# A change to a kernel

A Trainium2 kernel in Tile. Each change is traced through the code before it is run; then its result is given, and at the end why.

## The reference

~~~python
import math
import jax, jax.numpy as jnp
from jax import lax
import numpy as np
D_MODEL = 1024
BATCH = 1
SEQ = 512
DEPTH = 1
CHUNK = 64
LEFT_CHUNKS = 8
BAND = LEFT_CHUNKS + 1
N_HEADS = 16
HEAD_DIM = 64
D_ATTN = N_HEADS * HEAD_DIM
MAX_REL = 128
D_RNN = D_MODEL
N_RG_BLOCKS = 16
RG_BLOCK = D_RNN // N_RG_BLOCKS
CONV_W = 4
RG_C = 8.0
D_FF = ((8 * D_MODEL // 3 + 255) // 256) * 256
IN_COLS = 3 * D_ATTN + 2 * D_RNN + 2 * D_MODEL
EPS = 1e-6
NEG_INF = -1e30
kernel_name = "hybrid_chunked_attn_rglru_gated_block"
def rmsnorm(x, g):
    xf = x.astype(jnp.float32)
    var = jnp.mean(xf * xf, axis=-1, keepdims=True)
    return (xf * lax.rsqrt(var + EPS) * g.astype(jnp.float32)).astype(x.dtype)
def rel_bias_band(table):
    i = jnp.arange(CHUNK)[:, None]
    m = jnp.arange(BAND * CHUNK)[None, :]
    dist = i - m + LEFT_CHUNKS * CHUNK
    idx = jnp.clip(dist, -MAX_REL, MAX_REL) + MAX_REL
    return table[:, idx]
def chunked_band_attention(q, k, v, rel_table):
    B, S, _ = q.shape
    nc = S // CHUNK
    q = q.reshape(B, nc, CHUNK, N_HEADS, HEAD_DIM)
    k = k.reshape(B, nc, CHUNK, N_HEADS, HEAD_DIM)
    v = v.reshape(B, nc, CHUNK, N_HEADS, HEAD_DIM)
    pad = jnp.zeros((B, LEFT_CHUNKS, CHUNK, N_HEADS, HEAD_DIM), k.dtype)
    kp = jnp.concatenate([pad, k], axis=1)
    vp = jnp.concatenate([pad, v], axis=1)
    kb = jnp.concatenate([kp[:, j:j + nc] for j in range(BAND)], axis=2)
    vb = jnp.concatenate([vp[:, j:j + nc] for j in range(BAND)], axis=2)
    scale = 1.0 / math.sqrt(HEAD_DIM)
    s = jnp.einsum('bnqhd,bnkhd->bhnqk', q, kb).astype(jnp.float32) * scale
    s = s + rel_bias_band(rel_table).astype(jnp.float32)[None, :, None, :, :]
    key_chunk = jnp.arange(nc)[:, None] - LEFT_CHUNKS + (jnp.arange(BAND * CHUNK)[None, :] // CHUNK)
    valid = key_chunk >= 0
    s = jnp.where(valid[None, None, :, None, :], s, NEG_INF)
    p = jax.nn.softmax(s, axis=-1).astype(v.dtype)
    o = jnp.einsum('bhnqk,bnkhd->bnqhd', p, vb)
    return o.reshape(B, S, D_ATTN)
def causal_depthwise_conv(x, w, b):
    S = x.shape[1]
    xp = jnp.pad(x, ((0, 0), (CONV_W - 1, 0), (0, 0)))
    y = sum(xp[:, j:j + S] * w[j] for j in range(CONV_W))
    return y + b
def rg_lru(x, w_r, b_r, w_i, b_i, lam):
    B, S, D = x.shape
    xb = x.reshape(B, S, N_RG_BLOCKS, RG_BLOCK)
    r = jax.nn.sigmoid(jnp.einsum('bsnd,nde->bsne', xb, w_r).reshape(B, S, D) + b_r)
    i = jax.nn.sigmoid(jnp.einsum('bsnd,nde->bsne', xb, w_i).reshape(B, S, D) + b_i)
    log_a = -RG_C * r.astype(jnp.float32) * jax.nn.softplus(-lam.astype(jnp.float32))
    a = jnp.exp(log_a)
    mult = jnp.sqrt(-jnp.expm1(2.0 * log_a))
    bx = mult * (i * x).astype(jnp.float32)
    def combine(left, right):
        a1, b1 = left
        a2, b2 = right
        return a1 * a2, a2 * b1 + b2
    _, h = lax.associative_scan(combine, (a, bx), axis=1)
    return h.astype(x.dtype)
def setup_inputs(seed: int = 0) -> dict:
    key = jax.random.key(seed)
    ks = jax.random.split(key, 20)
    L = DEPTH
    def nrm(k, shape, fan_in):
        return jax.random.normal(k, shape, jnp.float32) * (fan_in ** -0.5)
    x = jax.random.normal(ks[0], (BATCH, SEQ, D_MODEL), jnp.float32)
    norm_mix_g = 1.0 + 0.05 * jax.random.normal(ks[1], (L, D_MODEL), jnp.float32)
    w_in = nrm(ks[2], (L, D_MODEL, IN_COLS), D_MODEL)
    b_merge = 0.01 * jax.random.normal(ks[3], (L, 2 * D_MODEL), jnp.float32)
    rel_table = 0.5 * jax.random.normal(ks[4], (L, N_HEADS, 2 * MAX_REL + 1), jnp.float32)
    w_attn_out = nrm(ks[5], (L, D_ATTN, D_MODEL), D_ATTN)
    conv_w = nrm(ks[6], (L, CONV_W, D_RNN), CONV_W)
    conv_b = 0.01 * jax.random.normal(ks[7], (L, D_RNN), jnp.float32)
    w_rg_r = nrm(ks[8], (L, N_RG_BLOCKS, RG_BLOCK, RG_BLOCK), RG_BLOCK)
    b_rg_r = 0.01 * jax.random.normal(ks[9], (L, D_RNN), jnp.float32)
    w_rg_i = nrm(ks[10], (L, N_RG_BLOCKS, RG_BLOCK, RG_BLOCK), RG_BLOCK)
    b_rg_i = 0.01 * jax.random.normal(ks[11], (L, D_RNN), jnp.float32)
    u = jax.random.uniform(ks[12], (L, D_RNN), jnp.float32, 0.9, 0.999)
    a0 = u ** (1.0 / RG_C)
    rg_lambda = jnp.log(a0) - jnp.log1p(-a0)
    w_rnn_out = nrm(ks[13], (L, D_RNN, D_MODEL), D_RNN)
    w_o = nrm(ks[14], (L, D_MODEL, D_MODEL), D_MODEL)
    norm_ffn_g = 1.0 + 0.05 * jax.random.normal(ks[15], (L, D_MODEL), jnp.float32)
    w_ffn_in = nrm(ks[16], (L, D_MODEL, 2 * D_FF), D_MODEL)
    w_ffn_out = nrm(ks[17], (L, D_FF, D_MODEL), D_FF)
    final_norm_g = 1.0 + 0.05 * jax.random.normal(ks[18], (D_MODEL,), jnp.float32)
    return {"x": x, "norm_mix_g": norm_mix_g, "w_in": w_in, "b_merge": b_merge,
            "rel_table": rel_table, "w_attn_out": w_attn_out, "conv_w": conv_w,
            "conv_b": conv_b, "w_rg_r": w_rg_r, "b_rg_r": b_rg_r, "w_rg_i": w_rg_i,
            "b_rg_i": b_rg_i, "rg_lambda": rg_lambda, "w_rnn_out": w_rnn_out, "w_o": w_o,
            "norm_ffn_g": norm_ffn_g, "w_ffn_in": w_ffn_in, "w_ffn_out": w_ffn_out,
            "final_norm_g": final_norm_g}
def reference(x, norm_mix_g, w_in, b_merge, rel_table, w_attn_out, conv_w, conv_b,
              w_rg_r, b_rg_r, w_rg_i, b_rg_i, rg_lambda, w_rnn_out, w_o,
              norm_ffn_g, w_ffn_in, w_ffn_out, final_norm_g):
    h = x
    splits = [D_ATTN, 2 * D_ATTN, 3 * D_ATTN, 3 * D_ATTN + D_RNN,
              3 * D_ATTN + 2 * D_RNN, 3 * D_ATTN + 2 * D_RNN + D_MODEL]
    for l in range(DEPTH):
        xn = rmsnorm(h, norm_mix_g[l])
        u = jnp.einsum('bsd,de->bse', xn, w_in[l])
        q, k, v, xr, gr, ga, gb = jnp.split(u, splits, axis=-1)
        ya = chunked_band_attention(q, k, v, rel_table[l]) @ w_attn_out[l]
        xc = causal_depthwise_conv(xr, conv_w[l], conv_b[l])
        hr = rg_lru(xc, w_rg_r[l], b_rg_r[l], w_rg_i[l], b_rg_i[l], rg_lambda[l])
        yb = (hr * jax.nn.gelu(gr)) @ w_rnn_out[l]
        gates = jax.nn.sigmoid(jnp.concatenate([ga, gb], axis=-1) + b_merge[l])
        g_a, g_b = jnp.split(gates, 2, axis=-1)
        h = h + (g_a * ya + g_b * yb) @ w_o[l]
        hn = rmsnorm(h, norm_ffn_g[l])
        gu = hn @ w_ffn_in[l]
        g, up = jnp.split(gu, 2, axis=-1)
        h = h + (jax.nn.silu(g) * up) @ w_ffn_out[l]
    return rmsnorm(h, final_norm_g)
_drawn_inputs = setup_inputs
def setup_inputs(seed=0):
    import zlib
    import numpy as np
    out = dict(_drawn_inputs(seed))
    spreads = {}
    factors = {'norm_mix_g': 2.9,
     'b_merge': 25.827,
     'conv_b': 3.199,
     'b_rg_r': 38.212,
     'b_rg_i': 34.542,
     'norm_ffn_g': 4.39}
    for name, (base, spread) in spreads.items():
        noise = np.random.default_rng([zlib.crc32(name.encode()), seed]).standard_normal(out[name].shape)
        drawn = base * np.exp(spread * noise) if base else spread * noise
        out[name] = __import__('jax').numpy.asarray(drawn.astype(out[name].dtype))
    for name, factor in factors.items():
        out[name] = (out[name] * factor).astype(out[name].dtype)
    return out
~~~

## The kernel

This version passes the check below. Parts that the changes do not touch are left out, as marked.

~~~python
from contextlib import ExitStack
import concourse.bass as bass
import concourse.tile as tile
from concourse import mybir
from concourse._compat import with_exitstack
from concourse.masks import make_identity
F32 = mybir.dt.float32
F32R = mybir.dt.float32r
AF = mybir.ActivationFunctionType
ALU = mybir.AluOpType
PSUM = bass.MemoryType.PSUM
P = 128
D = 1024
S = 512
# ... lines 15 to 28 left out
CW = 256
# ... lines 30 to 32 left out
def block_kernel(ctx: ExitStack, tc: tile.TileContext, x, norm_mix_g, w_in, b_merge, rel_table,
                 w_attn_out, conv_w, conv_b, w_rg_r, b_rg_r, w_rg_i, b_rg_i, rg_lambda,
                 w_rnn_out, w_o, norm_ffn_g, w_ffn_in, w_ffn_out, final_norm_g, out):
    nc = tc.nc
    pe, dve, act, pool, sp = nc.tensor, nc.vector, nc.scalar, nc.gpsimd, nc.sync
    def pool_of(name, bufs=1, side="left"):
        return tc.tile_pool(name=name, bufs=bufs, side=side, reuse_waits="tile")
    def opened(name, bufs=1, side="left"):
# ... lines 41 to 46 left out
    wp = ctx.enter_context(pool_of("wp", 2))
    tg_ = ctx.enter_context(pool_of("tg", 2))
# ... lines 49 to 56 left out
    def f(ap):
        return ap.bitcast(F32)
# ... lines 59 to 64 left out
    def split(hi, lo, src):
        act.activation(hi, src, AF.Copy)
        dve.tensor_sub(lo, src, f(hi))
    def split_pair(o, src):
        split(o[:, 0], o[:, 1], src)
    def cols(src, col, width=CW):
# ... lines 71 to 73 left out
    def plan(name, *parts, rows=0, kts=KT):
        index[name] = len(chunks)
        chunks.append((name, parts, rows, kts))
# ... lines 77 to 85 left out
    v_kinds = ("w11", "t1", "t2", "w22", "t3", "w21", "t4")
# ... lines 87 to 90 left out
    for kind in v_kinds:
# ... lines 92 to 98 left out
    o_kinds = ("w11", "w21", "t1", "t2", "w22", "t3", "t4")
    for kind in o_kinds:
        plan(f"o_{kind}")
    f_units = [f"f{w}{n}" for n in range(3) for w in "gu"]
    f_first = ("w11", "w21", "t4", "t1", "t2", "w22", "t3")
    for unit in f_units:
        for kind in f_first if unit == f_units[0] else v_kinds:
            plan(f"{unit}_{kind}")
    plain, paired = list(range(N_PLAIN)), list(range(N_PLAIN, FT // 2))
    def plan_out(cc, i):
        plan(f"fo{cc}_{i}", cols(w_ffn_out, cc * S, S), rows=2 * i * P, kts=2)
    def plan_block(kind, i):
        plan(f"{kind}_{i}", rows=2 * i * P)
# ... lines 112 to 117 left out
    for kind in ("t3b", "t4"):
# ... lines 119 to 123 left out
    whole, every = slice(0, CW), slice(0, S)
    raws = {}
    extra = {}
    def load(name, k):
        _, parts, rows, kts = chunks[index[name]]
        wide = sum(width for *_, width in parts)
        n = min(4 * CW // wide, kts - k)
        at = rows + k * P
        raw = wp.tile([P, n, wide], F32, tag="raw", bufs=3, name=f"raw_{name}_{k}")
        to = 0
        for src, col, width in parts:
            sp.dma_start(out=raw[:, :, to:to + width],
                         in_=src[at:at + n * P, col:col + width].rearrange("(k p) e -> p k e", p=P))
            to += width
        raws[name, k] = raw
    barrier = ["o_w11"]
    spare = [None]
    out_count = [0]
    out_room = [None]
    def out_home(name):
        n = out_count[0] = out_count[0] + 1
        pl, bufs = (wp, 4) if n % 7 in (1, 2, 3, 4) else (out_room[0], 3)
        return pl.tile([P, 2, 2, S], F32R, tag="whl", bufs=bufs, name=f"whl_{name}")
    lows = []
    def high_first(hi, lo, src):
        act.activation(hi, src, AF.Copy)
        lows.append(lambda: dve.tensor_sub(lo, src, f(hi)))
    def low_parts(n=0):
# ... lines 152 to 175 stand in the diff
        if kind == "t4":
            hl = spare[0].tile([P, 2, S], F32R, tag="act", bufs=13, name=f"whl_{name}")
        else:
            hl = out_home(name)
        if kind == "t4":
            if i not in t4_raw:
                raw = wp.tile([P, 2, S], F32, tag="raw", bufs=3, name=f"raw_{name}")
                for n, i_ in enumerate(paired[i - paired[0]:][:2]):
                    sp.dma_start(out=raw[:, n], in_=out_kept[i_][1, :, 0:S])
                    t4_raw[i_] = raw[:, n]
            raw = t4_raw[i]
        else:
            raw = wp.tile([P, 2, S], F32, tag="raw", bufs=3, name=f"raw_{name}")
        if kind == "t12":
            sp.dma_start(out=raw[:], in_=out_kept[i][:, :, S:].rearrange("c p n -> p c n"))
        elif kind == "t3b":
            sp.dma_start(out=raw[:, 0], in_=out_kept[i][0, :, 0:S])
            sp.dma_start(out=raw[:, 1], in_=w_ffn_out[rows + P:rows + 2 * P, S:])
        else:
            low_parts()
            high_first(hl[:, 0], hl[:, 1], raw)
            return lambda part, k, at=every: hl[:, part, at]
        low_parts()
        high_first(hl[:, 0], hl[:, 1], raw[:])
        return lambda part, k, at=every: hl[:, part, k, at]
    v_t1, v_t2 = [], []
    def v_raw(kind, kh, half, u):
        raw = wp.tile([P, 2, S], F32, tag="raw", bufs=3, name=f"raw_v_{kind}_{kh}{half}{u}")
        at = kh * S + u * CW
        for n, gr in enumerate(v_groups[half]):
            sp.dma_start(out=raw[:, :, n * CW:(n + 1) * CW],
                         in_=w_in[at:at + CW, C_V + gr * CW:C_V + (gr + 1) * CW].rearrange("(k p) e -> p k e", p=P))
        return raw[:]
    def v_weight_sums(u):
        b11, b12, b22 = v_raw("t", 0, 0, u), v_raw("t", 0, 1, u), v_raw("t", 1, 1, u)
        t1, t2 = (aw.tile([P, 2, S], F32, tag="v", bufs=4, name=f"v_t{n}_{u}")[:] for n in (1, 2))
        dve.tensor_sub(t1, b12, b11)
        dve.tensor_sub(t2, b22, t1)
        v_t1.append(t1)
        v_t2.append(t2)
    def v_weights(kind):
        hl = [wp.tile([P, 2, 2, S], F32R, tag="whl", bufs=4, name=f"whl_v_{kind}_{u}") for u in range(2)]
        for u in range(2):
            if kind == "t1":
                src = v_t1[u]
            elif kind in ("t2", "t4"):
                src = v_t2[u]
            elif kind == "t3":
                src = v_raw(kind, 0, 0, u)
                tc.keep_in_program_order(dve.tensor_sub(src, v_t2[u], src))
            else:
                src = v_raw(kind, int(kind[1]) - 1, int(kind[2]) - 1, u)
                if kind == "w21":
# ... lines 229 to 233 left out
    def kept_block(dst, w, kh, half, u):
        at = kh * S + u * CW
        sp.dma_start(out=dst, in_={"o": w_o, "f": w_ffn_in}[w][at:at + CW, half * S:half * S + S].rearrange("(k p) e -> p k e", p=P))
    def sums_kept(pl, w, u):
        tiles = [pl.tile([P, 2, S], F32R, tag=f"b{n}", name=f"{w}_b{n}_{u}")[:] for n in range(4)]
        b11, b12, b21, b22 = (f(b) for b in tiles)
        for n, b in enumerate((b11, b12, b21, b22)):
# ... lines 241 to 245 left out
        for n, b in ((1, b12), (2, b22), (3, b11)):
            if (w, n) in kept_sums:
                sp.dma_start(out=kept_sums[w, n][u], in_=b.rearrange("p k e -> p (k e)"))
        for n, hi, lo in ((3, tiles[1], tiles[0]), (4, tiles[3], tiles[2])):
            if (w, n) not in kept_parts:
                continue
            act.activation(hi, f(lo), AF.Copy)
            dve.tensor_sub(lo, f(lo), f(hi))
            for part, o in enumerate((hi, lo)):
                sp.dma_start(out=kept_parts[w, n][u][:, part * D:(part + 1) * D], in_=f(o).rearrange("p k e -> p (k e)"))
    o_room = []
    def kept_weights(w, kind):
        if (w, kind) == ("f", "t4"):
            hl = [[sums_room.tile([P, 2, S], F32R, tag=f"t{1 + u}{part}", bufs=1, name=f"whl_f_t4_{u}{part}") for part in range(2)]
                  for u in range(2)]
            for u in range(2):
                for part in range(2):
                    ins = sp.dma_start(out=f(hl[u][part][:]).rearrange("p k e -> p (k e)"), in_=kept_parts[w, 4][u][:, part * D:(part + 1) * D])
# ... lines 264 to 266 left out
        pl, bufs = (o_room[0], 2) if w == "o" and kind in ("w11", "t2", "t4") else (wp, 4)
        hl = [pl.tile([P, 2, 2, S], F32R, tag="whl", bufs=bufs, name=f"whl_{w}_{kind}_{u}") for u in range(2)]
        for u in range(2):
            if kind[0] == "t" and (w, int(kind[1])) in kept_parts:
                sp.dma_start(out=f(hl[u][:]).rearrange("p a k e -> p (a k e)"), in_=kept_parts[w, int(kind[1])][u])
                continue
            raw = wp.tile([P, 2, S], F32, tag="raw", bufs=3, name=f"raw_{w}_{kind}_{u}")
            if kind[0] == "w":
                kept_block(raw[:], w, int(kind[1]) - 1, int(kind[2]) - 1, u)
            else:
                sp.dma_start(out=raw[:].rearrange("p k e -> p (k e)"), in_=kept_sums[w, int(kind[1])][u])
            split(hl[u][:, 0], hl[u][:, 1], raw[:])
# ... lines 279 to 282 left out
    def f_raw(unit, kind, kh, side, u):
        wide = f_side(unit)
        f_loads[0] += 1
        pl, bufs = (room[0], 1) if f_loads[0] % 4 == 0 and room else (wp, 3)
        raw = pl.tile([P, 2, S], F32, tag="raw", bufs=bufs, name=f"raw_{unit}_{kind}_{kh}{side}{u}")
        at, col = kh * S + u * CW, "gu".index(unit[1]) * DFF + int(unit[2]) * 2 * S + side * wide
        sp.dma_start(out=raw[:, :, 0:wide], in_=w_ffn_in[at:at + CW, col:col + wide].rearrange("(k p) e -> p k e", p=P))
        return raw[:, :, 0:wide]
# ... lines 291 to 293 left out
    def f_weights(unit, kind):
        hl = [wp.tile([P, 2, 2, S], F32R, tag="whl", bufs=4, name=f"whl_{unit}_{kind}_{u}")[:, :, :, 0:f_side(unit)]
              for u in range(2)]
        srcs = []
        for u in range(2):
            if kind in ("t1", "t4"):
                src = f_sums[1 if kind == "t1" else 2, u]
            elif kind == "t2":
                tc.keep_in_program_order(f_sum(unit, 2, u, f_raw(unit, kind, 1, 1, u), f_sums[1, u]))
                src = f_sums[2, u]
            elif kind == "t3":
# ... lines 305 to 308 left out
            if kind == "w11":
                tc.keep_in_program_order(f_sum(unit, 1, u, f_raw(unit, kind, 0, 1, u), src))
            if kind == "w21":
                dve.tensor_sub(f_sums[2, u], src, f_sums[2, u])
            if kind in ("w11", "w21"):
                split(hl[u][:, 0], hl[u][:, 1], src)
            else:
                srcs.append(src)
        for u, src in enumerate(srcs):
            split(hl[u][:, 0], hl[u][:, 1], src)
        return lambda part, k: hl[k // 2][:, part, k % 2]
    def prefetch(n):
        while len(made) < min(n, len(chunks), index.get(barrier[0], len(chunks))):
            name, parts, rows, kts = chunks[len(made)]
            if name[:2] == "v_":
                made.append(v_weights(name[2:]))
                continue
            if name[:2] == "o_" or name[:3] == f_units[0]:
                made.append(kept_weights(name[0], name.split("_")[1]))
                continue
            if name[:3] in f_units:
                made.append(f_weights(*name.split("_")))
                continue
            if not parts:
                made.append(out_sums(name, rows))
                continue
            tiles = []
            wide = sum(width for *_, width in parts)
            step = 4 * CW // wide
            for k in range(0, kts, step):
# ... lines 339 to 341 left out
                elif name[:2] == "fo":
                    hl = out_home(name)
                else:
                    hl = wp.tile([P, 2, n_, wide], F32R, tag="whl", bufs=4, name=f"whl_{name}_{k}")
                if (name, k) not in raws:
                    load(name, k)
                raw = raws.pop((name, k))
                low_parts()
                split(hl[:, 0], hl[:, 1], raw[:])
                tiles.append(hl)
            made.append(lambda part, k, at, tiles=tiles, step=step: tiles[k // step][:, part, k % step, at])
# ... lines 353 to 357 left out
    def project(o, whl, c, xs, lo=0, hi=S):
        n = len(xs)
        for k in range(n):
            at = slice(c * P, (c + 1) * P)
            mm3(o[:, lo:hi], whl(0, k, at), whl(1, k, at),
                xs[k][:, 0, lo:hi], xs[k][:, 1, lo:hi], k == 0, k == n - 1)
    xt = [nm.tile([P, D], F32, name=f"x{t}") for t in range(NT)]
    for t in range(2):
        sp.dma_start(out=xt[t][:], in_=x[t * P:(t + 1) * P, :])
    idle = tg_.tile([P, S], mybir.dt.bfloat16, tag="tg", name="idle")
    dve.memset(idle[:], 0.0)
    busy = ps.tile([P, S], F32, tag="mm", bufs=4, name="busy")
    for _ in range(16):
# ... lines 371 to 381 left out
    for t in range(2, NT):
        sp.dma_start(out=xt[t][:], in_=x[t * P:(t + 1) * P, :])
    load("gr0", 0)
    wrg_raw = nm.tile([P, 8, 2, 64], F32, name="wrg_raw")
    for n, w in enumerate((w_rg_r, w_rg_i)):
        pairs = w.rearrange("(t two) d e -> two d t e", two=2)
        sp.dma_start(out=wrg_raw[0:64, :, n, :], in_=pairs[0])
        sp.dma_start(out=wrg_raw[64:128, :, 1 - n, :], in_=pairs[1])
    vr = nm.tile([NV, P], F32, name="vr")
    pool.dma_start(out=vr[V_CW:V_CW + 32, :], in_=conv_w.rearrange("w (t p) -> (w t) p", p=P))
    for at, vec, n in ((V_CB, conv_b, 8), (V_BR, b_rg_r, 8), (V_LAM, rg_lambda, 8), (V_BM, b_merge, 16),
                       (V_GF, norm_ffn_g, 8)):
        pool.dma_start(out=vr[at:at + n, :], in_=vec.rearrange("(t p) -> t p", p=P))
    for n in range(2):
        pool.dma_start(out=vr[V_BI:V_BI + 8, (1 - n) * 64:(1 - n) * 64 + 64],
                       in_=b_rg_i.rearrange("(t two p) -> two t p", two=2, p=64)[n])
# ... lines 398 to 405 left out
    def norm_half(pl, src, ssq, g, dst, half, name, whole_of, then=None, between=None, order=(0, 2, 4, 6), banks=None):
        xs = []
        for i in range(2):
            t = 2 * half + i
            rs = rstd(ssq[t], f"{name}{t}")
            xsc = pl.tile([P, D], F32, tag="xs", bufs=2, name=f"xs_{name}{t}")
            dve.tensor_scalar(xsc[:], src[t][:], rs[:, 0:1], None, ALU.mult)
            xs.append(xsc)
        if then:
            act.activation(warm[:], rs[:], then)
        for jp in order:
            if between:
                between(jp)
            pts = (banks(jp) if banks else
                   [ps.tile([P, 256], F32, tag=tag, bufs=2, name=f"pt_{name}{half}_{jp + j}") for j, tag in enumerate("ts")])
# ... lines 421 to 433 left out
    def features(pl, tag, name):
        t = pl.tile([P, KT, 2, S], F32R, tag=tag, name=name)
# ... lines 436 to 480 left out
    low, high = slice(0, S), slice(S, D)
    def junk_of(pl, tag, bufs, name):
        return pl.tile([P, D], F32, tag=tag, bufs=bufs, name=f"junk_{name}")
# ... lines 484 to 499 left out
    def scaled_rows(half, i, xs, rs, at, eng=None):
# ... lines 501 to 527 left out
    def chunk_in_parts(name):
        tiles = [wp.tile([P, 2, 4, CW], F32R, tag="whl", bufs=4, name=f"whl_{name}_{k}") for k in (0, 4)]
        def part(k, n, eng):
            if (name, k - k % 4) not in raws:
                load(name, k - k % 4)
            at = slice(k % 4, k % 4 + n)
            hi, lo, src = tiles[k // 4][:, 0, at], tiles[k // 4][:, 1, at], raws[name, k - k % 4][:, at]
            act.activation(hi, src, AF.Copy)
            eng.tensor_sub(lo, src, f(hi))
            if at.stop == 4:
                raws.pop((name, k - k % 4))
        made.append(lambda part_, k, at: tiles[k // 4][:, part_, k % 4, at])
        return part
    first = {}
    def first_half(name, ks):
# ... lines 543 to 545 left out
        for k in ks:
            for c in range(2):
                at = slice(c * P, (c + 1) * P)
# ... lines 549 to 552 left out
    def gate_weights():
        raw = wrg_raw[:].rearrange("p t a e -> p t (a e)")
        act.activation(wrg[:, 0], raw, AF.Copy)
        pool.tensor_sub(wrg[:, 1], raw, f(wrg[:, 0]))
    with tc.manual_schedule(engines={mybir.EngineType.Activation, mybir.EngineType.DVE, mybir.EngineType.Pool}):
# ... lines 558 to 592 left out
    def bias_tile(h):
# ... lines 594 to 596 left out
        sp.dma_start(out=b[:], in_=band)
# ... lines 598 to 601 left out
    ob_stack, obp = opened("ob", 1)
# ... lines 603 to 633 left out
    def rnn_gate_products(j, xch, tag):
        pos = [ps.tile([P, S], F32, tag=tag, bufs=4 if tag == "mm" else 2, name=f"rg{j}_{n}") for n in range(2)]
        for n, (wp_, xp) in enumerate(((0, 0), (1, 0), (0, 1))):
            for po, rows in zip(pos, (slice(0, HD), slice(HD, P))):
                ins = pe.matmul(po[:], wrg[rows, wp_, j], xch[rows, xp], start=n == 0, stop=n == 2)
# ... lines 639 to 641 left out
    def rnn_gates(j, xc, pos, g):
        gates = []
        for n in range(2):
            gt = rw.tile([P, S], F32, tag=f"gt{n}", bufs=(2, 3)[n], name=f"gt{j}_{n}")
            for blk, po in enumerate(pos):
# ... lines 647 to 649 left out
            gates.append(gt)
        tr, ti = gates
        if j % 2 == 0:
            u_pairs.append(rw.tile([P, 2, S], F32, tag="u", bufs=2, name=f"u{j}"))
# ... lines 654 to 662 left out
    def rnn_scan(j, u, a, ti, g):
# ... lines 664 to 666 left out
        if j % 2 == 0:
            rnn_pairs.append(rnp.tile([P, 2, 2, S], F32R, tag="big", bufs=4, name=f"rnn{j}"))
# ... lines 669 to 675 left out
    def gates_of(j):
        pos = [rnn_gate_products(j + c, conv[j + c][1], ("s", "mm")[c]) for c in range(2)]
        for c in range(2):
            xc, _, g = conv.pop(j + c)
            held.append(rnn_gates(j + c, xc, pos[c], g))
        act.activation(u_pairs[-1][:], u_pairs[-1][:], AF.Sqrt, scale=-1.0)
        while held:
            rnn.append(rnn_scan(*held.pop(0)))
# ... lines 684 to 705 left out
    with tc.manual_schedule(engines={mybir.EngineType.Activation, mybir.EngineType.DVE}):
        po = [tile_of("xr0", c, ahead=0) for c in range(2)]
        xc = [conv_in(0, po[0])]
        conv_taps(0, po[0], xc[0])
        prefetch(index["ga0"] + 1)
        xc.append(conv_in(1, po[1]))
        xch = [conv_out(0, xc[0])]
        conv_taps(1, po[1], xc[1])
        po = [tile_of("gr0", c, ahead=0) for c in range(2)]
        g = [gelu_in(0, po[0])]
        xch.append(conv_out(1, xc[1]))
        g.append(gelu_in(1, po[1]))
        prefetch(index["gb0"] + 1)
        for c in range(2):
            gelu_out(g[c], po[c])
            conv[c] = xc[c], xch[c], g[c]
    for j in range(0, KT, 2):
        if j:
            for c in range(2):
                conv[j + c] = rnn_conv(j + c, tile_of(f"xr{j}", c, ahead=2))
        for c in range(2):
            if j:
                po = tile_of(f"gr{j}", c, "t")
                conv[j + c] += (rnn_gelu(j + c, po),)
        if j:
            gates_of(j)
        for w in range(j // 4, 2):
            for c in range(2):
                gate(w, j + c)
            if j == w == 0:
# ... lines 736 to 742 stand in the diff
    def blocks(ap):
        return ap.rearrange("p (b i) -> p b i", i=P)
    def backwards(ap):
        return blocks(ap)[:, :, ::-1]
    def halves(e):
        own, other = slice(e * HD, e * HD + HD), slice(HD - e * HD, 2 * HD - e * HD)
        return own, other
    qk = {}
    def qk_pool(pr):
        return aw if pr % 2 else qkp
    def q_tile(pr):
        po = mm_tile(f"po_q{pr}")
        project(po, weights(f"qk{pr}"), 0, xnT)
        q = qk_pool(pr).tile([P, 2, S], F32R, tag="qk", bufs=3, name=f"q{pr}")
        for e in range(2):
            own, other = halves(e)
            src = backwards(po[own, :])
            act.activation(blocks(q[own, e]), src, AF.Copy, scale=0.125)
            dve.scalar_tensor_tensor(blocks(q[other, e]), src, 0.125, blocks(f(q[own, e])), ALU.mult, ALU.subtract)
        qk[pr] = [q]
    def k_tile(pr):
        po = mm_tile(f"po_k{pr}")
        project(po, weights(f"qk{pr}"), 1, xnT)
        kh = qk_pool(pr).tile([P, 2, S], F32R, tag="qk", bufs=3, name=f"kh{pr}")
        kl = qk_pool(pr).tile([P, 2, S], F32R, tag="qk", bufs=3, name=f"kl{pr}")
        for e in range(2):
            own, other = halves(e)
            act.activation(kh[own, e], po[own, :], AF.Copy)
            dve.tensor_sub(kl[own, e], po[own, :], f(kh[own, e]))
            act.activation(kh[other, e], po[own, :], AF.Copy)
# ... lines 773 to 780 stand in the diff
    rw2_stack.close()
    rw_stack.close()
    aw2_stack, aw2 = opened("aw2", 2)
    aw_stack, aw = opened("aw", 2, "right")
    vs = {}
    def x_block(half, kh, part):
        return xn_all[:, 4 * kh:4 * kh + 4, part, half * 256:half * 256 + 256]
    def x_sums():
        s, s3 = (zp.tile([P, 4, 256], F32, tag="late", bufs=2, name=f"v_s{n}")[:] for n in (1, 3))
        out = {}
        def parted(key, src):
            pl, tag = (aw, "v") if key == "s4" else (aw2, "pt")
            hi, lo = (pl.tile([P, 4, 256], F32R, tag=tag, bufs=4, name=f"v_{key}{n}") for n in "hl")
            split(hi[:], lo[:], src)
            out[key] = hi, lo
        def chain(dst, first_, *rest):
            (op, one, two) = first_
            tc.keep_in_program_order(op(dst, one, two))
            for op, one in rest:
                op(dst, dst, one)
        add, sub = dve.tensor_add, dve.tensor_sub
        chain(s, (add, x_block(1, 0, 0), x_block(1, 1, 0)), (add, x_block(1, 0, 1)), (add, x_block(1, 1, 1)))
        parted("s1", s)
        chain(s, (sub, s, x_block(0, 0, 0)), (sub, x_block(0, 0, 1)))
        parted("s2", s)
        chain(s3, (sub, x_block(0, 0, 0), x_block(1, 0, 0)), (add, x_block(0, 0, 1)), (sub, x_block(1, 0, 1)))
        chain(s, (sub, x_block(0, 1, 0), s), (add, x_block(0, 1, 1)))
        return out, parted, s, s3
    def v_pairs(gr, half):
        if gr in v_groups[0]:
            o = aw.tile([P, 2, S], F32R, tag="v", bufs=4, name=f"v{gr}_{half}")[:]
        elif gr == v_groups[1][0]:
# ... lines 813 to 818 left out
    def v_all(sums):
# ... lines 820 to 822 left out
        def product(banks, kind, rows, start):
            w = weights(f"v_{kind}")
            for a in range(2):
                for k in range(4):
                    if isinstance(rows, str):
                        hi, lo = (o[:, k, a * P:(a + 1) * P] for o in out[rows])
                    else:
                        hi, lo = (x_block(*rows, part)[:, k, a * P:(a + 1) * P] for part in range(2))
                    mm3(banks[a][:], hi, lo, w(0, k), w(1, k), start and k == 0, k == 3, parts=True)
# ... lines 832 to 834 left out
        def given(half, side, src):
            for a in range(2):
                for n, gr in enumerate(v_groups[side]):
                    v = vs[gr][2 * half + a]
                    split(v[:, :, 0::3], v[:, :, 1:3], src(a)[:, n * CW:(n + 1) * CW].rearrange("p (a b d) -> p a b d", a=2, b=2))
# ... lines 840 to 845 left out
        product(x_, "w11", (0, 0), True)
        keeps = [rnp.tile([P, 2, 2, S], F32, tag="big", bufs=4, name=f"v_keep{n}") for n in range(2)]
        v_big.append(rnp.tile([P, 2, 2, S], F32R, tag="big", bufs=4, name="v_big"))
        x1, x2, z1 = keeps[0][:, 0], keeps[0][:, 1], keeps[1][:, 0]
        keep(x1, x_)
        product(z_, "t1", "s1", True)
        keep(z1, z_)
        parted("s4", s)
        product(x_, "t2", "s2", False)
        keep(x2, x_)
        parted("s3", s3)
        product(z_, "w22", "s4", False)
# ... lines 858 to 860 left out
        product(y_, "w21", (0, 1), True)
        summed(x1, y_, 0, 0)
        product(x_, "t4", (1, 1), False)
# ... lines 864 to 894 left out
    def transposed(h, prob):
        pp = [aw2.tile([P, 2, S], F32R, tag="pt", bufs=4, name=f"pp{h}_{i}") for i in range(3)]
        for i, kbs in enumerate(((0,), (1,), (2, 3))):
# ... lines 898 to 904 left out
        return pp
    aT = []
    aT_pairs = []
    oacc = []
    def weigh(h, pp):
        pr, e = divmod(h, 2)
        own, other = halves(e)
        if e == 0:
            oacc.append(tg_.tile([P, S], F32, tag="tg", name=f"oacc{pr}"))
        acc = oacc[pr]
        po = mm_tile(f"o{h}")
        for kb in range(NT):
            i, lo, n = ((0, 0, 512), (1, 0, 384), (2, 0, 256), (2, 256, 128))[kb]
            st = vs[pr // 2][kb][:, pr % 2, 2 * e:2 * e + 2].rearrange("p a d -> p (a d)")
            for part in range(2):
                pe.matmul(po[:, S - n:S], st, pp[i][:, part, lo:lo + n], start=kb == 0 and part == 0, stop=kb == NT - 1 and part == 1)
        act.activation(acc[own, :], po[other, :], AF.Copy)
        dve.tensor_add(acc[own, :], po[own, :], acc[own, :])
        if e == 1:
            if pr % 2 == 0:
                aT_pairs.append(rnp.tile([P, 2, 2, S], F32R, tag="big", bufs=4, name=f"aT{pr}"))
            o = aT_pairs[-1][:, pr % 2]
            split(blocks(o[:, 0]), blocks(o[:, 1]), backwards(acc[:]))
            aT.append(o)
    def fill(h):
        if h >= 12:
            if h % 2 == 0:
# ... lines 932 to 942 stand in the diff
    probs = {}
    for j in range(KT):
        if j in (4, 6):
            probs[j // 2 - 2] = scores(j // 2 - 2)
        po = mm_tile(f"po_yb{j}")
        project(po, weights(f"yb{j - j % 2}"), j % 2, rnn)
        if j in (3, 5):
            v_weight_sums(j // 2 - 1)
        dve.scalar_tensor_tensor(zB[j], zB[j], 1.0, po[:], ALU.add, ALU.mult)
    with tc.manual_schedule(engines={mybir.EngineType.PE}):
        v_all(sums)
        for h in range(HEADS):
            pp = transposed(h, probs.pop(h))
            fill(h)
# ... lines 957 to 963 stand in the diff
    ow_stack, owp = opened("ow")
    barrier[0] = "fo0_3"
    m_all, mT = features(xnp, "xn", "mT")
    ms_all, msT = features(msp, "ms", "ms")
    o_room.append(owp)
    low_, high_ = slice(0, 256), slice(256, S)
    for j in range(KT):
        py = mm_tile(f"po_ya{j}")
        project(py, weights(f"ya{j - j % 2}", 2 if j >= 4 else 1), j % 2, aT)
        dve.scalar_tensor_tensor(ta[j], ta[j], 1.0, py[:], ALU.add, ALU.mult)
        dve.tensor_add(ta[j], ta[j], zB[j])
        at = low_ if j < 4 else every
        split(mT[j][:, 0, at], mT[j][:, 1, at], ta[j][:, at])
        if j < 4:
            s3 = tg_.tile([P, 256], F32, tag="tg", name=f"ms3_{j}")
            dve.tensor_sub(s3[:], ta[j][:, low_], ta[j][:, high_])
            split(msT[j][:, 0, high_], msT[j][:, 1, high_], s3[:])
        else:
            i = j - 4
            dve.tensor_add(ta[j][:, high_], ta[i][:, high_], ta[j][:, high_])
            dve.tensor_sub(ta[i][:, low_], ta[j][:, high_], ta[i][:, low_])
# ... lines 985 to 991 stand in the diff
    hp = ctx.enter_context(pool_of("h", 1, "right"))
    sums_room = ctx.enter_context(pool_of("sums", 1, "right"))
    hn_stack, hnp = opened("hnT", 1, "right")
    ht = [hp.tile([P, D], F32, name=f"h{t}") for t in range(NT)]
    for t in range(NT):
        act.dma_start(out=ht[t][:], in_=x[t * P:(t + 1) * P, :])
    x32_stack, x32p = opened("x32", 1, "right")
    bl = {(kh, half): hnp.tile([P, 2, 4, 256], F32R, name=f"hn{kh}{half}") for kh, half in ((0, 0), (1, 0), (1, 1))}
    x32 = [x32p.tile([P, 2, S], F32, name=f"x32_{i}") for i in range(4)]
    def f_at(k, half):
        return x32[k // 2][:, k % 2, half * 256:half * 256 + 256]
    def hn_at(k, part, half):
        return bl[k // 4, half][:, part, k % 4] if (k // 4, half) in bl else None
    hsq = []
    m_rows = {"x11": (m_all, 0, 0), "x12": (m_all, 1, 0), "x21": (m_all, 0, 1), "x22": (m_all, 1, 1),
              "s1": (ms_all, 1, 1), "s2": (ms_all, 0, 0), "s3": (ms_all, 0, 1), "s4": (ms_all, 1, 0)}
    q2 = [cp.tile([P, 2], F32, name=f"hsq2_{t}") for t in range(NT)]
    def o_product(banks, kind, rows, start):
        w = weights(f"o_{kind}", 2)
        src, kh, half = m_rows[rows]
        for a in range(2):
            toks = slice(half * 256 + a * P, half * 256 + (a + 1) * P)
            for k in range(4):
                mm3(banks[a][:], src[:, 4 * kh + k, 0, toks], src[:, 4 * kh + k, 1, toks], w(0, k), w(1, k),
                    start and k == 0, k == 3, parts=True)
    def o_add(banks, half, cc, last=False):
        for a in range(2):
# ... lines 1019 to 1023 left out
            if last:
                junk = tg_.tile([P, S], F32, tag="tg", name=f"hj{t}_{cc}")
                act.activation(junk[:], hs, AF.Square, accum_out=q2[t][:, cc:cc + 1])
    def o_rows(half):
        for a in range(2):
# ... lines 1029 to 1031 left out
            hsq.append(q[:])
    ox, oz = ([mm_tile(f"o_{n}{a}") for a in range(2)] for n in "xz")
    oy = [mm_tile(f"o_y{a}", "t") for a in range(2)]
    def o_last_rows(jp):
        if jp == 4:
            o_product(ox, "t4", "x22", False)
# ... lines 1038 to 1040 left out
    in_order.enter_context(tc.manual_schedule(engines={mybir.EngineType.PE}))
    o_product(ox, "w11", "x11", True)
    o_add(ox, 0, 0)
    o_product(oy, "w21", "x12", True)
    o_add(oy, 0, 0, True)
    o_product(oz, "t1", "s1", True)
    o_add(oz, 1, 1)
    tc.keep_in_program_order(act.activation(warm[:], eps_t[:], AF.Sqrt))
    o_product(ox, "t2", "s2", False)
    o_add(ox, 0, 1)
    o_product(oz, "w22", "s4", False)
# ... lines 1052 to 1068 left out
    f_rows = {"w11": (0, 0), "w21": (1, 0), "t4": (1, 1), "t1": "s1", "t2": "s2", "w22": "s4", "t3": "s3"}
    def f_product(banks, unit, kind, start, ahead=1, of=(0, 1), ks=range(4)):
        w = weights(f"{unit}_{kind}", ahead)
        rows = f_rows[kind]
        src = bt[rows] if isinstance(rows, str) else bl[rows]
        for a in of:
            at = slice(a * P, (a + 1) * P)
            for k in ks:
                mm3(banks[a], src[:, 0, k, at], src[:, 1, k, at], w(0, k), w(1, k), start and k == 0, k == 3, parts=True)
    def f_banks(unit, name, tag="mm"):
        return [mm_tile(f"{unit}_{name}{a}", tag)[:, 0:f_side(unit)] for a in range(2)]
    def f_keep(pl, unit, name, **kw):
        t = pl.tile([P, 2, S], F32, name=f"keep_{unit}_{name}", **kw)
# ... lines 1082 to 1085 left out
    def gated(unit, half, side, banks, keep=None):
        for a in range(2):
            o = sg[2 * half + a, side]
            if unit[1] == "g":
# ... lines 1090 to 1092 left out
                if unit == f_units[0] and half == side == a == 0:
                    tc.keep_in_program_order(ins)
            else:
                if keep:
                    dve.tensor_add(keep[a], banks[a], keep[a])
                (pool if keep and (unit != f_units[-1] or side) else dve).tensor_mul(o, o, keep[a] if keep else banks[a])
# ... lines 1099 to 1107 left out
    def turn(n=2):
        for _ in range(min(n, len(turns))):
            turns.pop(0)()
# ... lines 1111 to 1117 left out
    def first_products(jp):
        n = (4, 6, 0, 2).index(jp)
        if n:
            f_product(fy, "fg0", "w21", True, of=((n - 1) // 2,), ks=((0, 1), (2, 3))[(n - 1) % 2])
    def turned_in(jp):
        return fz if jp in (6, 2) else [mm_tile(f"pt_ffn1_{jp + j}", "s") for j in range(2)]
    f_product(fx, "fg0", "w11", True)
    kept(x1, fx)
    norm_half(x32p, ht, hsq, gf, hn_at, 1, "ffn", f_at, None, first_products, (4, 6, 0, 2), turned_in)
    f_product(fy, "fg0", "w21", True, of=(1,), ks=(2, 3))
# ... lines 1128 to 1140 left out
    f_product(fz, "fg0", "t4", True)
    kept(y4, fz)
    x_sum("s2", dve.tensor_sub, lambda i: own_half("s1", i), lambda i: of_x(0, 0, i))
    x_sum("s4", dve.tensor_sub, lambda i: of_x(1, 0, i), lambda i: own_half("s2", i))
    x_sum("s3", dve.tensor_sub, lambda i: of_x(0, 0, i), lambda i: of_x(0, 1, i))
    x32_stack.close()
    sc_stack, sc = opened("sc", 3, "right")
    room.append(sc)
    fz = f_banks("fg0", "t", "t")
    f_product(fz, "fg0", "t1", True)
    kept(z1, fz)
    f_product(fx, "fg0", "t2", False)
    kept(x2, fx)
    f_product(fz, "fg0", "w22", False)
    gated("fg0", 0, 1, fz, x2)
    f_product(fx, "fg0", "t3", False)
    gated("fg0", 1, 1, fx, z1)
    gated("fg0", 1, 0, fx, y4)
    actT = {}
    def split_act(i):
        o = act2[i]
        if i == 0:
            hi = acp.tile([P, 2, S], F32R, tag="act", bufs=13, name=f"act_hi{i}")
        else:
            hi = sums_room.tile([P, 2, S], F32R, tag=("t10", "t11", "t20", "t21")[i - 1], bufs=1, name=f"act_hi{i}")
        lo = acp.tile([P, 2, S], F32R, tag="act", bufs=13, name=f"act_lo{i}")
        act.activation(hi[:], o[:], AF.Copy)
# ... lines 1168 to 1173 stand in the diff
            sg = {(t, side): sc.tile([P, S], F32, tag="sg", bufs=8, name=f"sg{n}_{t}{side}")[:, 0:f_side(unit)]
                  for t in range(NT) for side in range(2)}
            fx = f_banks(unit, "x")
            fz = f_banks(unit, "z")
        else:
            fz = f_banks(unit, "z")
            fx = f_banks(unit, "x")
        if last:
            for i in range(8, FT // 2):
                act_tile(i)
# ... lines 1184 to 1200 stand in the diff
        f_product(fx, unit, "t3", False)
        gated(unit, 1, 1, fx, z1)
# ... lines 1203 to 1210 stand in the diff
    in_order.close()
    osq = [cp.tile([P, 4], F32, name=f"osq{t}") for t in range(NT)]
    left, right_ = {}, {}
    spare_tags = ["t10", "t11", "t20", "t21"][N_PLAIN - 1:]
    ohp = []
    def pair_tile(i, name):
        if spare_tags:
            return sums_room.tile([P, 2, 2, 256], F32R, tag=spare_tags.pop(), bufs=1, name=f"{name}{i}")
        return ohp[0].tile([P, 2, 2, 256], F32R, tag="act", bufs=PAIR_TILES, name=f"{name}{i}")
    def a_first(i):
        o, left[i] = act2[i], pair_tile(i, "left")
        split(left[i][:, :, 0], left[i][:, :, 1], o[:, :, 0:256])
    def a_sums(i):
        o, right_[i] = act2[i], pair_tile(i, "right")
        s = tg_.tile([P, 2, 256], F32, tag="tg", name=f"s_{i}")
        a11, a12, a21, a22 = (o[:, c, t * 256:t * 256 + 256] for t in range(2) for c in range(2))
        dve.tensor_add(s[:, 1], a21, a22)
        dve.tensor_sub(s[:, 0], s[:, 1], a11)
        dve.tensor_sub(a11, a11, a21)
        dve.tensor_sub(a12, a12, s[:, 0])
        split(right_[i][:, :, 0], right_[i][:, :, 1], s[:])
    def a_second(i):
        split(left[i][:, :, 0], left[i][:, :, 1], act2[i][:, :, 0:256])
    def a_last(i):
        split(right_[i][:, 0, 0], right_[i][:, 0, 1], act2[i][:, 1, 256:])
    def out_pair(o, t, i, w, start=False, at=every):
        for c in range(2):
            toks = slice(t * P, (t + 1) * P)
            mm3(o, actT[2 * i + c][0][:, toks], actT[2 * i + c][1][:, toks], w(0, c, at), w(1, c, at),
                start and c == 0, False, parts=True)
    def out_block(o, lhs, which, a, w, k, start, at=every):
        toks = slice(a * P, (a + 1) * P)
        mm3(o, lhs[:, which, 0, toks], lhs[:, which, 1, toks], w(0, k, at), w(1, k, at), start, False, parts=True)
    def h_add(cc, t, po, at=every):
        hs = ht[t][:, cc * S + at.start:cc * S + at.stop]
        dve.tensor_add(hs, po, hs)
    def h_sum(cc, t, po, i, at=every):
        hs = ht[t][:, cc * S + at.start:cc * S + at.stop]
        dve.tensor_add(hs, po, hs)
        junk = tg_.tile([P, S], F32, tag="tg", name=f"oj{t}_{i}")
        act.activation(junk[:, at], hs, AF.Square, accum_out=osq[t][:, i:i + 1])
    scaled = {}
    def h_scale(cc, t, at=every):
        if t not in scaled:
            scaled[t] = ohp[0].tile([P, D], F32, tag="act", bufs=PAIR_TILES, name=f"hg{t}")
        n = slice(cc * S + at.start, cc * S + at.stop)
        dve.tensor_mul(scaled[t][:, n], ht[t][:, n], g_fin[:, n])
    parts = {}
    def out_norm(t, i):
        part = cp.tile([P, 1], F32, tag="part", bufs=5, name=f"part{t}_{i}")
        dve.tensor_scalar(part[:], osq[t][:, i:i + 1], 1.0 / D, parts[t][:, 0:1] if i else EPS, ALU.mult, ALU.add)
        parts[t] = part
    def h_norm(t, i):
        o = scaled[t]
        sd = cp.tile([P, 1], F32, tag="sd", bufs=4, name=f"osd{t}")
        act.activation(sd[:], osq[t][:, i:i + 1], AF.Sqrt, bias=parts[t][:], scale=1.0 / D)
        rs = cp.tile([P, 1], F32, tag="rs", bufs=4, name=f"ors{t}")
        dve.reciprocal(rs[:], sd[:])
        act.activation(o[:, 0:384], o[:, 0:384], AF.Copy, scale=rs[:, 0:1])
        dve.tensor_scalar(o[:, 384:], o[:, 384:], rs[:, 0:1], None, ALU.mult)
        sp.dma_start(out=out[t * P:(t + 1) * P, 384:], in_=o[:, 384:])
        act.dma_start(out=out[t * P:(t + 1) * P, 0:384], in_=o[:, 0:384])
    def bank(tag, name):
        return ps.tile([P, S], F32, tag=tag, bufs=4 if tag == "mm" else 2, name=name)
# ... lines 1275 to 1281 stand in the diff
        for i in plain:
            w = weights(f"fo0_{i}", 3)
            for t in range(NT):
                out_pair(po[t][:], t, i, w, i == 0)
            if i + 2 in plain:
                split_act(i + 2)
            if i == 0:
                turn(3)
                sc_stack.close()
                bt_stack.close()
                hn_stack.close()
                ohp.append(ctx.enter_context(pool_of("act_hi", 1, "right")))
                out_room[0] = ctx.enter_context(pool_of("out", 1, "right"))
                barrier[0] = None
            else:
                for _ in range(2):
                    spread(firsts, 1)
                    spread(sums, 1)
                spread(firsts, 1)
        pq = [bank("s", f"p_out{a}") for a in range(2)]
        last_pairs = paired[-3:]
        def two_sided(one, two, then=None):
            held_ = []
            for n, i in enumerate(paired):
                one(n, i)
                if i in last_pairs:
                    held_.append(lambda n=n, i=i: two(n, i))
                else:
                    two(n, i)
# ... lines 1311 to 1359 left out
        if plain[:-2]:
            h_add(1, 3, po[3][:, CW:S], slice(CW, S))
# ... lines 1362 to 1390 left out
        pieces = [*((t, every) for t in range(3)), (3, slice(0, CW)), (3, slice(CW, S))]
        last = bank("t", "po_last")
        for n, (t, at) in enumerate(pieces):
            o = po[t][:, at] if n < 4 else last[:, 0:CW]
# ... lines 1395 to 1408 left out
_INS = ["x", "norm_mix_g", "w_in", "b_merge", "rel_table", "w_attn_out", "conv_w", "conv_b", "w_rg_r", "b_rg_r",
        "w_rg_i", "b_rg_i", "rg_lambda", "w_rnn_out", "w_o", "norm_ffn_g", "w_ffn_in", "w_ffn_out", "final_norm_g"]
def kernel(**inputs):
# ... lines 1412 to 1416 left out
    for name in _INS:
# ... lines 1418 to 1421 left out
        args.append(nc.dram_tensor(f"in_{name}_dram", a.shape, mybir.dt.from_np(a.dtype), kind="ExternalInput").ap())
    args.append(nc.dram_tensor("out_0_dram", (S, D), F32, kind="ExternalOutput").ap())
# ... lines 1424 to 1427 left out
~~~

## The check

Each version is built for the chip and then run in the instruction-level simulator with its race detector on. The run must end, and the outputs must be finite and agree with the reference within bounds. A version can fail by a data race, a semaphore race, a deadlock, NaN or inf, wrong values, a read of memory that it has not written, or a refusal by the build. The simulator fills memory that was never written with NaN and refuses most reads of bytes that still belong to an earlier tile. Tile gives a tile its slot at its first write; tiles of one tag take their slots in the order in which the code first writes them, while other ready work may be reordered; a deadlock over slots is found when the kernel is built. The race detector takes semaphore waits and drains, with what follows from them, as order. Queue order serves between TensorE's matmuls and transposes, except in the row-tile case below; on another engine it does not order a compute instruction's write after an earlier compute instruction's read, whatever the distance. It also counts as data races, when nothing orders them, two engines on one PSUM bank and 32-partition quadrant, reads included; two matmuls from different row tiles of one tiling mode into one bank and quadrant; and two Pool instructions in which different Q7 cores both read or both write the same 16 partitions, the cores being counted from each operand's start partition. A wait on an engine's compute instruction covers its earlier compute instructions. Most reads of SBUF or PSUM bytes last written under another tensor's name are refused, padding included.

## Change 1, to the kernel above

~~~diff
--- before.py
+++ after.py
@@ -152,24 +152,32 @@
         while len(lows) > n:
             lows.pop(0)()
     out_kept = {i: dr.tile([2, P, D], F32, name=f"out_t{i}") for i in paired}
-    out_raw, t4_raw = {}, {}
+    out_raw, t4_raw = [], {}
     to_keep = list(paired)
-    def out_blocks(pl=None, tags=("raw", "raw"), bufs=3):
-        i = to_keep.pop(0)
-        out_raw[i] = [(pl or wp).tile([P, 2, S], F32R, tag=tag, bufs=bufs, name=f"raw_out{i}_{n}")[:] for n, tag in enumerate(tags)]
-        out_raw[i] = [f(raw) for raw in out_raw[i]]
-        for n, raw in enumerate(out_raw[i]):
-            at = (2 * i + n) * P
-            sp.dma_start(out=raw, in_=w_ffn_out[at:at + P, :].rearrange("p (c n) -> p c n", c=2))
+    def out_blocks(tiles, i, at=every):
+        for n, raw in enumerate(tiles):
+            rows = (2 * i + n) * P
+            sp.dma_start(out=raw, in_=w_ffn_out[rows:rows + P, :].rearrange("p (c n) -> p c n", c=2)[:, :, at])
+        out_raw.append((tiles, i, at))
     def out_sums_kept():
-        i = next(iter(out_raw))
-        one, two = out_raw.pop(i)
+        (one, two), i, at = out_raw.pop(0)
         tc.keep_in_program_order(dve.tensor_sub(one[:, 1], one[:, 1], one[:, 0]))
         dve.tensor_sub(two[:, 1], two[:, 1], one[:, 1])
         dve.tensor_sub(one[:, 0], two[:, 1], one[:, 0])
         dve.tensor_sub(two[:, 0], two[:, 0], two[:, 1])
         for n, raw in enumerate((one, two)):
-            sp.dma_start(out=out_kept[i][n], in_=raw.rearrange("p c n -> p (c n)"))
+            sp.dma_start(out=out_kept[i][n].rearrange("p (c n) -> p c n", c=2)[:, :, at], in_=raw)
+    halves_left = []
+    def out_half():
+        if out_raw:
+            out_sums_kept()
+        elif halves_left or to_keep:
+            if not halves_left:
+                i = to_keep.pop(0)
+                halves_left.extend((i, slice(lo, lo + CW)) for lo in (0, CW))
+            i, at = halves_left.pop(0)
+            tiles = [tg_.tile([P, 2, CW], F32, tag="tg", name=f"half_out{i}_{at.start}_{n}")[:] for n in range(2)]
+            out_blocks(tiles, i, at)
     def out_sums(name, rows):
         kind, i = name.split("_")
         i = int(i)
@@ -736,7 +744,7 @@
                 gates_of(j)
         if j in (0, 2):
             for tags in (("b0", "b1"), ("b2", "b3"))[j > 0:]:
-                out_blocks(obp, tags, 1)
+                out_blocks([f(obp.tile([P, 2, S], F32R, tag=tag, name=f"{tag}_out{j}")[:]) for tag in tags], to_keep.pop(0))
                 out_sums_kept()
         if j:
             sums_kept(obp, "oof"[j // 2 - 1], (0, 1, 0)[j // 2 - 1])
@@ -773,8 +781,6 @@
             pool.tensor_copy(kl[other, e], kl[own, e])
         qk[pr] += [kh, kl]
     q_tile(0)
-    out_blocks(obp, ("b2", "b3"), 1)
-    out_sums_kept()
     k_tile(0)
     sums_kept(obp, "f", 1)
     ob_stack.close()
@@ -932,11 +938,6 @@
                 z_tiles("a", (h - 8,))
             return gate(0, h - 8)
         (k_tile if h % 2 else q_tile)(2 + h // 2)
-    def kept_at(n, where):
-        if n in where and out_raw:
-            out_sums_kept()
-        if n + 1 in where and to_keep:
-            out_blocks()
     q_tile(1)
     k_tile(1)
     sums = x_sums()
@@ -957,7 +958,10 @@
             if h + 2 < HEADS:
                 probs[h + 2] = scores(h + 2)
             weigh(h, pp)
-            kept_at(h, (1, 9, 11, 13))
+            if h in (1,):
+                out_sums_kept()
+            if h + 1 in (1,):
+                out_blocks([wp.tile([P, 2, S], F32, tag="raw", bufs=3, name=f"raw_out{h}_{n}")[:] for n in range(2)], to_keep.pop(0))
     aw2_stack.close()
     aw_stack.close()
     ms_stack, msp = opened("ms")
@@ -985,7 +989,6 @@
             dve.tensor_sub(ta[j][:, low_], ta[j][:, low_], ta[i][:, low_])
             split_pair(msT[j], ta[j])
             split(msT[i][:, 0, low_], msT[i][:, 1, low_], ta[i][:, low_])
-        kept_at(j, ())
     z_stack.close()
     qk_stack.close()
     rnn_stack.close()
@@ -1168,6 +1171,9 @@
         (dve if i > 2 else pool).tensor_sub(lo[:], o[:], f(hi[:]))
         for c in range(2):
             actT[2 * i + c] = (hi[:, c], lo[:, c])
+    def spare_work(kind):
+        if unit in f_units[1:5] and kind in ("w11", "t1", "w21", "t4"):
+            out_half()
     for unit in f_units[1:]:
         n, last = int(unit[2]), unit == f_units[-1]
         if unit[1] == "g":
@@ -1184,17 +1190,21 @@
         x1, x2, z1 = (f_keep(sc, unit, n_, tag="keep", bufs=3) for n_ in ("x1", "x2", "z1"))
         f_product(fx, unit, "w11", True)
         kept(x1, fx)
+        spare_work("w11")
         turn()
         f_product(fz, unit, "t1", True)
         kept(z1, fz)
+        spare_work("t1")
         turn()
         f_product(fx, unit, "t2", False)
         kept(x2, fx)
+        spare_work("t2")
         turn()
         if last:
             split_act(0)
         f_product(fz, unit, "w22", False)
         gated(unit, 0, 1, fz, x2)
+        spare_work("w22")
         turn()
         if last:
             split_act(1)
@@ -1203,8 +1213,10 @@
         fy = f_banks(unit, "y", "t")
         f_product(fy, unit, "w21", True)
         gated(unit, 0, 0, fy, x1)
+        spare_work("w21")
         f_product(fx, unit, "t4", False, 2 if last else 1)
         gated(unit, 1, 0, fx)
+        spare_work("t4")
         if unit[1] == "u":
             turns += turns_of(n, sg)
     turn(3)
@@ -1275,7 +1287,7 @@
     def spread(todo, n):
         for _ in range(min(n, len(todo))):
             todo.pop(0)()
-    with tc.manual_schedule(engines={mybir.EngineType.PE, mybir.EngineType.DVE}):
+    with tc.manual_schedule(engines={mybir.EngineType.PE, mybir.EngineType.DVE, mybir.EngineType.Activation}):
         po = [bank("mm", f"po_out0_{t}") for t in range(NT)]
         firsts = [lambda i=i: a_first(i) for i in paired]
         sums = [lambda i=i: a_sums(i) for i in paired]
~~~

### Trace

1. The diff, hunk by hunk.
 - Hunk 1 turns `out_raw` from a dict into a list of `(tiles, i, at)`, makes `out_blocks(tiles, i, at)` take tiles from the caller, and stores to a column slice of `out_kept[i][n]`. It adds `out_half`, using tag `tg` of `tg_` in [P, 2, 256] F32.
 - Hunk 2: the j = 0 and j = 2 calls make obp tiles b0..b3 themselves.
 - Hunk 3 removes one pair after `q_tile(0)`.
 - Hunks 4, 5 and 6 remove `kept_at`, leaving one pair at h = 0 (load) and h = 1 (sums) on tag `raw`.
 - Hunks 7, 8 and 9 add `spare_work`, called in the FFN units.
 - Hunk 10 adds Activation to the manual schedule of the output phase.

2. Is every kept pair still written? D_FF = 11·256 = 2816, so with 128-row tiles there are 22 row tiles and 11 pairs; `paired = range(N_PLAIN, 11)`. `N_PLAIN` is not printed.
 - Old count: j = 0 pops two, j = 2 one, after `q_tile(0)` one, and `kept_at` pops at h = 0, 8, 10, 12 at most four. That is at most 8, and the passing code needs all of them, so `paired` has at most 8.
 - New count: two, one, and one at h = 0 make 4. At most 4 pairs remain, or 8 halves.
 - `f_units` is fg0, fu0, fg1, fu1, fg2, fu2; `f_units[1:5]` is fu0, fg1, fu1, fg2. Four kinds each give 16 calls, and a half takes two (load, then sums).
 - 8·2 = 16, so the last call, "t4" of fg2, does the last sums. With 7 pairs, 12 calls suffice and the rest find both lists empty. The count closes for either size.

3. Does the alternation hold? At the first call `out_raw` is empty: the j entries are popped right after each load, and h = 1 pops the entry of h = 0. Trip 1 (fu0 w11): `to_keep.pop(0)`, then two slices (0,256) and (256,512); the first is loaded. Trip 2 (t1): sums and store. Trip 3 (w21): loads 256..512 of the same pair. Trip 4 (t4): sums. Trip 16: sums, nothing left. The closure's `unit` is the loop variable, set before any call. `spare_work("t2")` and `("w22")` do nothing.

4. Are the values the same? The sums combine `one[:, c]` and `two[:, c]` at equal n, with c the 512-column half. A slice of n takes matching columns from both c, so cutting at 256 commutes with the four subtractions. Source `[P, 2, 512][:, :, at]` is [P, 2, 256], as are the tile and the `out_kept` slice. Both halves together cover 2·2·256 = 1024 columns of each of two rows of `out_kept[i]`. For the full calls `at` is `every`, giving [P, 2, 512] on both sides.

5. Are operands legal? The subtractions are F32, SBUF to SBUF on VectorE, all starting at partition 0, so no quadrant mismatch arises. The raw tiles at h = 0 are now F32 instead of bitcast F32R, matching the other `raw` tiles. The obp tiles stay F32R under `f(...)`, and their pool was opened with bufs 1, so dropping `bufs=1` changes nothing. The DMA rows are 1 KiB runs of 256 F32. SP issues them without cast or accumulation.

6. Can a reader of `out_kept` come before the moved writes? Reads happen in `out_sums` while prefetching chunks without parts. Those chunks are planned after the units: prefetch in fg2 runs at ahead 1, which stays within fg2 or the first chunk of fu2. The last store is issued after `f_product(... "t4" ...)` of fg2, in program order before all of fu2's products. `out_kept` is a Tile DRAM tile, so a later load gets a wait on both half stores; the same-queue order is not relied on. The Trainium skill says a DMA that reads what another wrote needs the first one's completion semaphore, and Tile supplies it.

7. Tag `tg`: are two slots enough? The half tile is 2·256·4 = 2048 bytes per partition, the same as [P, S] F32, so no space grows. One half takes both slots from load to store. Printed `tg` users are: idle, oacc, ms3, hj, before the FFN; s_ and oj, after. Between load (w11) and sums (t1) stand `turn()`, `f_product` and `kept`; between w21 and t4 stand `f_product` and `gated`. The printed `f_keep` call uses tag `keep` in `sc`, and the printed `gated` lines use `sg` and keeps. The bodies of `turns_of` and `act_tile` are left out. A `tg` tile there would wait for the sums; outside the PE manual schedule DVE may still reorder, though. No printed line makes a cycle.

8. Can the next half overwrite a tile being stored? Load of half 2 takes slots whose last accessors are the store DMAs of half 1. Tile's release depends on every accessor, so the load waits for those stores. The earlier `hj` tiles are released by ACT before. The `s_{i}` tiles in the output phase wait for the last stores, which depend only on earlier work.

9. Slot order for the removed blocks. At h = 0 two of three `raw` slots are held until the stores of h = 1, as before; loads in between rotate the third slot as before. The three later groups at 8, 10, 12 vanish, which only frees slots. In obp, b2/b3 now pass from the j = 2 use straight to `sums_kept`, each released by its own store. No wait other than those of the removed instructions is lost.

10. `keep_in_program_order` on the first subtraction: does it force a cycle? It waits for its load, which waits for the previous half's store, which follows the previous sums. Every link points backwards in program order, as do the kept `f_sum` instructions beside it.

11. ACT in program order in the output phase: can ACT block itself? A cycle needs a first write, on ACT or on an engine that ACT waits for, whose slot is freed only by later code.
 - `split` writes hi on ACT and lo on DVE, and DVE was in order already; a blocked hi would have blocked DVE before the change too.
 - Prefetched `whl` tiles rotate over 4 + 3 slots, with ahead 3 in the `plain` loop, so the slot's previous tile is about seven chunks back. `raw` has three slots, and `low_parts()` flushes the deferred subtraction before the next hi.
 - `oj` tiles in `tg` are touched by ACT alone; `sd` and `rs` have four slots for four `t`.
 - `h_norm` runs sqrt, DVE reciprocal, ACT scale, ACT DMA: all forward.
 Lines 1311 to 1408 are partly left out, so the full order there cannot be walked.

12. Weighing. The pair count closes exactly at 16 calls, the columns partition correctly, and readers follow writers. The riskiest new access is the half tile in the two-slot tag `tg`, held across unseen `turn` bodies; the printed FFN lines use `keep` and `sg` instead, and release follows the store. Next is in-order ACT, where a deadlock would be the failure. The forecast is a pass, with deadlock the main alternative.

Verdict before the run: it passes the check (chance of passing: 82 in 100).

### Result

The version passed the check.

## Why change 1 passed

A near version produced NaN or inf:

~~~text
NonfiniteError: out_t10_99 has 131072 nan elements, 100%
~~~

From that version to this one:

~~~diff
--- before.py
+++ after.py
@@ -959,4 +959,8 @@
                 probs[h + 2] = scores(h + 2)
             weigh(h, pp)
+            if h in (1,):
+                out_sums_kept()
+            if h + 1 in (1,):
+                out_blocks([wp.tile([P, 2, S], F32, tag="raw", bufs=3, name=f"raw_out{h}_{n}")[:] for n in range(2)], to_keep.pop(0))
     aw2_stack.close()
     aw_stack.close()
~~~

The easiest break was the count of pair sums written to `out_kept`. The trips of j = 0 and j = 2 pop two pairs and one; h = 0 pops one more, and h = 1 runs its sums and stores. `spare_work` fires for four kinds in four units: 16 calls. Each half takes two calls, load then sums, so 8 halves, which are four pairs. 3 + 1 + 4 = 8. The name `out_t10` shows that pair 10 is kept, so eight pairs mean `paired` is 3 to 10.

The near version lacks only the h = 0 load and h = 1 sums. It writes 3 + 4 = 7 pairs; the sixteenth call finishes pair 9, and pair 10 stays in `to_keep`. Nothing writes `out_kept[10]`, so the fill is NaN throughout: "100%". The message names no reading instruction; the count of 131072 fits the read `out_kept[i][:, :, S:]`, 2·128·512 elements, so the `t12` load is likely.

The rule is in the code: every pair in `paired` must be popped, summed and stored before its sums are loaded, and nothing tests that `to_keep` ends empty. The check's NaN fill makes the omission visible. What a chip would read there was not run.

The trace in hindsight. The forecast was right. Step 2 decided it: 4 pairs before the FFN plus 16 calls at two per half reach exactly 8, with no call to spare. The near run confirms that 8 is the real size, which the trace had only as an upper bound, `N_PLAIN` being unprinted. One sentence of step 9 is false, without effect on the forecast: b2/b3 already passed from the j = 2 use straight to `sums_kept` before the change, and the removed pair stood after `q_tile(0)`, between the `sums_kept` of j = 6 and `sums_kept(obp, "f", 1)`. Step 7 rested on the unseen bodies of `turns_of` and `act_tile`, and step 11 on the partly hidden output phase; the pass settles both for the build and the simulator, so no slot deadlock arises there. Step 12 called the `tg` half tile the riskiest access, while the near run exposes the pair count that step 2 had already closed.

To carry over. When work that fills a kept buffer is moved from fixed places into a limited number of spare calls, count the calls against the pieces, including load and store as separate calls, and check that the work list is empty before the first reader.
